# A change to a kernel

A Trainium2 kernel in raw Bass. Each change is traced through the code before it is run; then its result is given, and at the end why.

## The inputs

From the reference program:

~~~python
D_MODEL = 1024
BATCH = 1
SEQ = 256
DEPTH = 2
CHUNK = 64
N_MIXERS = 2
N_POOL_LAYERS = (DEPTH + 1) // 2
N_ATTN_LAYERS = DEPTH // 2
RMS_EPS = 1e-6
POOL_WINDOWS = (2, 4, 8, 16)
POOL_GROUPS = len(POOL_WINDOWS)
POOL_GW = D_MODEL // POOL_GROUPS
N_HEADS = 8
HEAD_DIM = 64
D_ATTN = N_HEADS * 2 * HEAD_DIM
Q_BLOCK = 128
ATTN_SCALE = HEAD_DIM ** -0.5
SUBLN_EPS = 1e-5
NEG_INF = -1e30
N_GROUPS = 4
EXPERTS_PER_GROUP = 8
N_EXPERTS = N_GROUPS * EXPERTS_PER_GROUP
TOP_K = 2
D_EXPERT = 512
DISPATCH_BLOCK = 256
kernel_name = "hybrid_pool_diffattn_hiermoe"
_drawn_inputs = setup_inputs
def setup_inputs(seed: int = 0) -> dict:
    key = jax.random.key(seed)
    ks = jax.random.split(key, 24)
    f32 = jnp.float32
    D = D_MODEL
    def nrm(k, shape, scale):
        return jax.random.normal(k, shape, f32) * scale
    return {
        "x": nrm(ks[0], (BATCH, SEQ, D), 1.0),
        "norm_mix_g": 1.0 + nrm(ks[1], (DEPTH, D), 0.02),
        "norm_ffn_g": 1.0 + nrm(ks[2], (DEPTH, D), 0.02),
        "pool_w": nrm(ks[3], (N_POOL_LAYERS, POOL_GROUPS, POOL_GW, POOL_GW), POOL_GW ** -0.5),
        "pool_scale": 1.0 + nrm(ks[4], (N_POOL_LAYERS, D), 0.02),
        "attn_wq": nrm(ks[5], (N_ATTN_LAYERS, D, D_ATTN), D ** -0.5),
        "attn_wk": nrm(ks[6], (N_ATTN_LAYERS, D, D_ATTN), D ** -0.5),
        "attn_wv": nrm(ks[7], (N_ATTN_LAYERS, D, D_ATTN), D ** -0.5),
        "attn_wo": nrm(ks[8], (N_ATTN_LAYERS, D_ATTN, D), D_ATTN ** -0.5),
        "attn_lq1": nrm(ks[9], (N_ATTN_LAYERS, HEAD_DIM), 0.1),
        "attn_lk1": nrm(ks[10], (N_ATTN_LAYERS, HEAD_DIM), 0.1),
        "attn_lq2": nrm(ks[11], (N_ATTN_LAYERS, HEAD_DIM), 0.1),
        "attn_lk2": nrm(ks[12], (N_ATTN_LAYERS, HEAD_DIM), 0.1),
        "attn_subln_g": 1.0 + nrm(ks[13], (N_ATTN_LAYERS, 2 * HEAD_DIM), 0.02),
        "moe_wg": nrm(ks[14], (DEPTH, D, N_GROUPS), D ** -0.5),
        "moe_bg": nrm(ks[15], (DEPTH, N_GROUPS), 0.01),
        "moe_we": nrm(ks[16], (DEPTH, D, N_EXPERTS), D ** -0.5),
        "moe_be": nrm(ks[17], (DEPTH, N_EXPERTS), 0.01),
        "moe_w1": nrm(ks[18], (DEPTH, N_EXPERTS, D, D_EXPERT), D ** -0.5),
        "moe_w3": nrm(ks[19], (DEPTH, N_EXPERTS, D, D_EXPERT), D ** -0.5),
        "moe_w2": nrm(ks[20], (DEPTH, N_EXPERTS, D_EXPERT, D), D_EXPERT ** -0.5),
        "final_g": 1.0 + nrm(ks[21], (D,), 0.02),
    }
def setup_inputs(seed=0):
    import zlib
    import numpy as np
    out = dict(_drawn_inputs(seed))
    spreads = {}
    factors = {'attn_lq1': 5.111,
     'attn_lk1': 8.0,
     'attn_subln_g': 10.373,
     'moe_bg': 9.282,
     'moe_be': 3.298,
     'final_g': 7.547,
     'attn_lq2': 8.0,
     'attn_lk2': 8.0}
    for name, (base, spread) in spreads.items():
        noise = np.random.default_rng([zlib.crc32(name.encode()), seed]).standard_normal(out[name].shape)
        drawn = base * np.exp(spread * noise) if base else spread * noise
        out[name] = __import__('jax').numpy.asarray(drawn.astype(out[name].dtype))
    for name, factor in factors.items():
        out[name] = (out[name] * factor).astype(out[name].dtype)
    return out
~~~

## The kernel

This version passes the check below. Parts that the changes do not touch are left out, as marked.

~~~python
import math
from contextlib import ExitStack
import numpy as np
import concourse.bass as bass
from concourse import mybir
F32 = mybir.dt.float32
I32 = mybir.dt.int32
ALU = mybir.AluOpType
ACT = mybir.ActivationFunctionType
AX = mybir.AxisListType.X
P = 128
S, D = 256, 1024
TH = S // P
KT = D // P
NH, HD = 8, 64
NG, EPG = 4, 8
NE = NG * EPG
F = 512
JT = F // P
SB = 32
NB = 2
CAP = SB * NB
PASSES = S // CAP
E4 = P // SB
# ... lines 25 to 29 left out
NGRP = NE // E4
# ... lines 31 to 35 left out
WINDOWS = (2, 4, 8, 16)
RMS_EPS, SUB_EPS = 1e-6, 1e-5
BIG = 1024.0
PEN = 1e30
LAM_INIT = 0.8 - 0.6 * math.exp(-0.3)
LW = P + S
# ... lines 42 to 53 stand in the diff
def shape_constants():
    c = np.zeros((P, C_ALL), np.float32)
    i = np.arange(P)
    c[:, C_ID:C_ID + P] = np.eye(P)
    c[:, C_U:C_U + P] = i[:, None] < i[None, :]
    c[:, C_ONE:C_ONE + P] = 1.0
    for half, at, keys in ((0, 0, P), (1, P, S)):
        q, k = i[:, None] + half * P, np.arange(keys)[None, :]
        c[:, C_DIST + at:C_DIST + at + keys] = np.where(k // 64 <= q // 64, np.abs(q - k), 1e33)
    c[:, C_IOTA:C_IOTA + CAP] = np.arange(CAP) + 1
    c[:, C_PLACE:C_PLACE + NE] = np.arange(NE) - BIG
    c[:, C_GROUP:C_GROUP + NE] = np.arange(NE) // EPG - BIG
    for g, win in enumerate(WINDOWS):
        t = np.arange(S)
# ... lines 68 to 75 stand in the diff
    with ExitStack() as ctx:
        def sb(name, shape, dt=F32):
            return ctx.enter_context(nc.sbuf_tensor(name, shape, dt))
        def sem(name):
            return ctx.enter_context(nc.semaphore(name))
        ring = sb("ring", [P, RING, CH])
        x_sb = sb("x_sb", [P, TH, D])
        h_sb = sb("h_sb", [P, TH, D])
        hT = sb("hT", [P, KT, S])
        late = sb("late", [P, 2048])
        spare = sb("spare", [P, CH])
        gain = late[:, 0:D]
        gcol = sb("gcol", [P, 3, KT])
        rrow = late[:, D:D + 2 * S].rearrange("p (a s) -> p a s", a=2)
        cst = sb("cst", [P, C_BAND])
        work = sb("work", [P, 6144])
        work2 = sb("work2", [P, 2304])
        wr = sb("wr", [P, 2, KT, NR])
        rb = sb("rb", [P, 2, NR])
# ... lines 95 to 97 left out
        W = sb("W", [P, TH, NE])
# ... lines 99 to 108 left out
        ssq, mean_x, root_x, newt_x = (small[:, c:c + 2] for c in (0, 2, 4, 6))
# ... lines 110 to 112 left out
        we_raw = work[:, 3584:4096].rearrange("p (l n) -> p l n", l=2)
        wg_raw = work2[:, 0:64].rearrange("p (l n) -> p l n", l=2)
        band = work[:, 0:len(WINDOWS) * BW]
# ... lines 116 to 130 left out
        onehot = work2[:, 0:1024].rearrange("p (u t b e s) -> p u t b e s", u=2, t=TH, b=NB, e=E4)
        gated = work2[:, 1024:1536].rearrange("p (t b e s) -> p t b e s", t=TH, b=NB, e=E4)
# ... lines 133 to 135 left out
        ps = ctx.enter_context(nc.psum_tensor("ps", [P, 8, 512], F32))
        acc = ps[:, 0:4, :].rearrange("p (t n) w -> p t n w", t=TH)
# ... lines 138 to 140 left out
        EARLY = (0, 1, 2, 3)
        LOGITS, RANKS = (5, 7), (6, 5)
# ... lines 143 to 149 left out
        s_c, s_band, s_pw, s_wraw, s_rb, s_lam = (sem(n) for n in ("s_c", "s_band", "s_pw", "s_wraw", "s_rb", "s_lam"))
# ... lines 151 to 153 left out
        gain_in, gcol_in = sem("gain_in"), sem("gcol_in")
# ... lines 155 to 158 left out
        s_wave, s_go, s_xa = sem("s_wave"), sem("s_go"), sem("s_xa")
# ... lines 160 to 165 left out
        s_x2 = sem("s_x2")
        s_h = sem("s_h")
        s_r = sem("s_r")
# ... lines 169 to 171 left out
        s_tr = sem("s_tr")
# ... lines 173 to 195 left out
        main = moe_sems("m")
# ... lines 197 to 217 left out
        def _(sp):
            def load(slot, src, signal):
# ... lines 220 to 222 left out
                sp.dma_start(dst, src).then_inc(signal, 16)
            def load_half(layer, c, half, signal):
                cols = slice(2048 * half, 2048 * half + 2048)
                sp.dma_start(ring[:, c % RING, cols], chunk_parts(layer, c // CPE, c % CPE)[:, cols]).then_inc(signal, 16)
            def row(dst, src):
                return sp.dma_start(dst, src.to_broadcast([P] + list(src.shape[1:])))
            for r, g in enumerate((norm_mix_g[0:1, :], pool_scale[0:1, :])):
                sp.dma_start(rows[32 * r:32 * r + 1, :], g).then_inc(s_rows, 16)
            for t in range(TH):
# ... lines 232 to 245 stand in the diff
            for layer in range(2):
                if layer == 1:
                    sp.dma_start(spare[:, :], chunk_parts(1, 1, CPE - 1)).then_inc(s_spare, 16)
                for slot in range(RING):
                    if layer == 1 and slot == RING - 2:
                        sp.wait_ge(s_o, NH)
                        sp.dma_start(aside[1], w2_aside[:, 2048:4096]).then_inc(s_aside, 16)
                        sp.wait_ge(s_os, NH)
                        sp.dma_start(late[:, :], chunk_parts(1, 2, CPE - 1)[:, 2048:4096]).then_inc(s_late, 16)
                    if layer == 1:
# ... lines 256 to 261 stand in the diff
                steady = CPE * BODY
                def stream(it, c):
                    e, j = divmod(c - RING, CPE)
                    sp.wait_ge(used[j], it * BODY + (layer * NE + e + 1))
                    load(c % RING, chunk_parts(layer, it * BODY + c // CPE, c % CPE), loaded[c % RING])
                for c in range(RING, steady):
                    if layer == 1 and c == LATE_C:
                        sp.wait_ge(s_half, 1)
                        load_half(1, c, 0, loaded[c % RING])
                        load_half(1, c + 1, 0, s_early)
                    elif layer == 1 and c == LATE_C + 1:
                        sp.wait_ge(used[1], NE + 1)
                        load_half(1, c, 1, loaded[c % RING])
                    elif c == LAST_C:
                        sp.wait_ge(used[(c - RING) % CPE], layer * NE + (c - RING) // CPE + 1)
                        load_half(layer, c, 0, s_first)
                        sp.wait_ge(used[(c + 1 - RING) % CPE], layer * NE + (c + 1 - RING) // CPE + 1)
# ... lines 279 to 281 left out
                        sp.wait_ge(used[(c + 2 - RING) % CPE], layer * NE + (c + 2 - RING) // CPE + 1)
# ... lines 283 to 286 left out
                if layer == 1:
                    row(gain[:, :], final_g.rearrange("(a d) -> a d", a=1)).then_inc(gain_in, 16)
                fb = more[layer]
                sp.wait_ge(s_route, layer + 1)
                most = sp.value_load(cnt[0:1, NE + NGRP:NE + NGRP + 1], min_val=0, max_val=S)
                with sp.If(most > CAP):
                    sp.wait_ge(main["y"], NE * (layer + 1))
                    with sp.Fori(0, PASSES - 1) as m:
                        with sp.If(most > CAP * m + CAP):
                            with sp.Fori(0, NE) as e:
# ... lines 297 to 299 left out
                                sp.wait_ge(fb["y"], n + 1)
                                sp.sem_inc(fb["passed"], 1)
                if layer == 0:
                    for c in range(ACH):
                        e, j = divmod(CPE * NE - RING + c, CPE)
                        sp.wait_ge(used[j], e + 1)
                        load(c, attn_parts(c), loaded[c])
                    for i, w in enumerate((lq1, lk1, lq2, lk2)):
                        row(lam4[:, i, :], w[0:1, :]).then_inc(s_lam, 16)
# ... lines 309 to 315 stand in the diff
        @block.gpsimd
        def _(pool):
            pool.wait_ge(s_wraw, 32)
            for layer in range(2):
                pool.tensor_copy(wr[:, layer, :, 0:NG], wg_raw[:, layer, :].rearrange("p (k n) -> p k n", k=KT)).then_inc(s_wr, 1)
                pool.tensor_copy(wr[:, layer, :, NG:NR], we_raw[:, layer, :].rearrange("p (k n) -> p k n", k=KT)).then_inc(s_wr, 1)
        @block.tensor
        def _(pe):
            def transposes(number, t):
                pe.wait_ge(s_x2, 2 * number + t + 1)
                if number == 1:
                    pe.wait_ge(s_xa, t + 1)
                for k in range(KT):
                    mm = pe.transpose(ps[:, 2 * t + k // 4, (k % 4) * P:(k % 4 + 1) * P],
                                      x_sb[:, t, :].rearrange("p (q k) -> p k q", k=KT)[:, k, :], ident)
                    if k % 4 == 3:
                        mm.then_inc(s_tr, 1)
            def keep_clock(products, bank):
                for _ in range(products):
                    pe.matmul(ps[:, bank, :], zero, cst[:, 0:512], start=True, stop=True)
            def broadcast(r, bank):
                p = slice(32 * r, 32 * r + 1)
                for i in range(2):
                    mm = pe.matmul(ps[:, bank + i, :], ones_row[p, :], rows[p, 512 * i:512 * (i + 1)], start=True, stop=True)
                mm.then_inc(s_bc, 1)
            def wait_hT(number, t):
                pe.wait_ge(s_hT[0], 2 * number + t + 1)
                pe.wait_ge(s_hT[1], min(2 * number + t + 1, 5))
            def logits_of(layer, number, t):
                wait_hT(number, t)
                for k in range(KT):
                    mm = pe.matmul(ps[:, LOGITS[t], 0:NR], hT[:, k, t * P:(t + 1) * P],
                                   wr[:, layer, k, :], start=(k == 0), stop=(k == KT - 1))
                mm.then_inc(s_lg, 1)
            def ranks(layer, t):
                pe.wait_ge(s_A, 2 * layer + t + 1)
                if t > 0:
                    pe.matmul(ps[:, RANKS[t], 0:NE], ones, A[:, 0, :], start=True, stop=False)
                pe.matmul(ps[:, RANKS[t], 0:NE], upper, A[:, t, :], start=(t == 0), stop=True).then_inc(s_rk, 1)
            def token_counts():
                pe.matmul(ps[:, RANKS[0], 0:NE], ones, A[:, 0, :], start=True, stop=False)
                pe.matmul(ps[:, RANKS[0], 0:NE], ones, A[:, 1, :], start=False, stop=True).then_inc(s_count, 1)
# ... lines 358 to 369 left out
            def first_blocks(layer, t):
                pe.wait_ge(s_hn, 2 * layer + t + 1)
                if t == 0:
                    pe.wait_ge(s_place0, layer + 1)
                else:
                    pe.wait_ge(main["onehot"], layer * (NGRP + 1) + 1)
                for r in range(E4):
                    for q in range(KPR):
                        kt = KPR * r + q
                        mm = pe.matmul(xg_ps(EARLY[r])[:, q, 0:P], h_sb[:, t, kt * P:(kt + 1) * P],
                                       onehot[:, 0, t].rearrange("p b e s -> p (b e s)")[:, 0:P],
                                       start=(t == 0 and q == 0), stop=(t == TH - 1), skip_group_check=True)
                    if t == TH - 1:
                        mm.then_inc(main["xg"], 1)
# ... lines 384 to 391 left out
            def group(s, g, u, placed, rounds, fullest, tokens, chunk, gates_of, first=False, last=None, short=False):
                def second_block(count, step):
                    if short:
                        return
                    if count is None:
                        step()
                    else:
                        with pe.If(count > SB):
                            step()
                def expert(k):
                    n1 = g * E4 + k + 1
                    count = None if short else tokens(k)
                    by_halves = last is not None and k == E4 - 1
                    if by_halves:
                        pe.wait_ge(s_first, 32 * (last + 1))
# ... lines 407 to 409 left out
                    w = ring[:, lo:hi + 1:hi - lo, :].rearrange("p m (k n) -> p m k n", k=KT)
                    def gate_up(b, kts):
                        for kt in kts:
                            if k == 0 and b == 0 and kt % KPR == 0:
                                pe.wait_ge(s["xgc"], rounds + (kt // KPR + 1 - E4))
                            for j in range(JT):
                                mm = pe.matmul(gu_ps[SB * j:SB * (j + 1), b, :, :], xg[:, u, kt, b, k, :],
                                               w[:, :, kt, P * j:P * (j + 1)], start=(kt == 0 and b == 0),
                                               stop=(kt == KT - 1), skip_group_check=True)
                        return mm
                    gate_up(0, range(0, 4))
                    second_block(count, lambda: gate_up(1, range(0, 4)))
                    if first and k == 0:
                        gate_up(0, range(4, 5)).then_inc(s_half, 1)
                    if by_halves:
                        for j in range(2):
                            chunk(k, j)
                    gate_up(0, range(5 if first and k == 0 else 4, 7))
                    second_block(count, lambda: gate_up(1, range(4, 8)))
                    gate_up(0, range(7, 8)).then_inc(s["gu"], 1)
                    if k == 0:
                        pe.wait_ge(s["onehot"], placed + 1)
                    else:
                        pe.wait_ge(s["xgc"], rounds + k)
                    if k == 2 and last is None:
                        pe.wait_ge(s["gtc"], gates_of)
                    gather(s["xg"], 1 - u, k)
                    if last is not None:
                        pe.wait_ge(s_g4, last * E4 + k + 1)
                        for b in range(1 if short else NB):
                            for t in range(TH):
                                mm = pe.transpose(gt4_ps[:, b, t * P:(t + 1) * P],
                                                  gated4[:, t, b, :, :].rearrange("p i s -> p (i s)"), ident)
                        mm.then_inc(s_gt4, 1)
                    elif k == E4 - 1:
                        keep_clock(FILL_LAST, 7)
                    if k == 1 and last is None:
                        pe.wait_ge(s["gated"], gates_of)
                        pe.wait_ge(s["xgc"], rounds + k + 1)
                        for b in range(1 if short else NB):
                            for t in range(TH):
                                mm = pe.transpose(gt_ps[:, b, t * P:(t + 1) * P],
                                                  gated[:, t, b, :, :].rearrange("p e s -> p (e s)"), ident)
                        mm.then_inc(s["gt"], 1)
# ... lines 454 to 457 left out
                    def down(w, b, js):
                        for j in js:
                            wj = w[j // 2][:, D * (j % 2):D * (j % 2 + 1)]
                            for i in range(4):
                                mm = pe.matmul(y_ps[SB * i:SB * (i + 1), b, :], actT[:, b, SB * j:SB * (j + 1)],
# ... lines 463 to 576 left out
            def passes(layer, most):
                fb = more[layer]
                with pe.Fori(0, PASSES - 1) as m:
                    with pe.If(most > CAP * m + CAP):
                        first_gather(fb, m * (NGRP + 1) + 1)
                        with pe.Fori(0, NGRP // 2) as pair:
                            for u in range(2):
# ... lines 584 to 587 left out
                                placed = m * (NGRP + 1) + pair * 2 + (u + 1)
                                group(fb, g, u, placed, placed * E4, lambda: None, lambda k: None, chunk, g + 1)
            pe.wait_ge(s_z, 1)
            pe.wait_ge(s_rows, 32)
            broadcast(0, 4)
            broadcast(1, 6)
            pe.wait_ge(s_h, 2)
            pe.wait_ge(s_band, 16)
# ... lines 596 to 603 stand in the diff
            for t in range(TH):
                if t == 1:
                    pe.wait_ge(s_bcc, 1)
                for g in range(4):
                    if t == 0:
                        pe.wait_ge(s_mixT[g % 2], g // 2 + 1)
                    for c in range(2):
                        mm = pe.matmul(ps[:, 4 + 2 * t + g // 2, (g % 2) * S:(g % 2 + 1) * S],
                                       mixT[:, 2 * g + c, t * P:(t + 1) * P], pw[:, g, c, :],
                                       start=(c == 0), stop=(c == 1))
                mm.then_inc(s_po, 1)
            pe.wait_ge(s_c, 16)
            pe.wait_ge(s_wr, 4)
            for t in range(TH):
# ... lines 618 to 628 stand in the diff
                u = CPE * NE // RING + 1
                def matrix(c, kt):
                    return ring[:, c + kt // 4, :].rearrange("p (k n) -> p k n", k=4)[:, kt % 4, :]
                for t in range(TH):
                    wait_hT(1, t)
                    for kt in range(KT):
                        if t == 0 and kt % 4 == 0:
                            pe.wait_ge(loaded[kt // 4], 16 * u)
                        if t == 0 and kt == KT - 2:
                            transposes(1, 1)
                        for i in range(2):
                            mm = pe.matmul(ps[:, 2 * t + i, :], hT[:, kt, t * P:(t + 1) * P],
                                           matrix(0, kt)[:, 512 * i:512 * (i + 1)], start=(kt == 0), stop=(kt == KT - 1))
                    mm.then_inc(s_vp, 1)
                pe.wait_ge(s_diag, 1)
                for t in range(TH):
                    mm = pe.matmul(ps[:, 4, t * P:(t + 1) * P], ones, diag[:, t, :], start=True, stop=True)
                mm.then_inc(s_rr, 1)
                def queries_keys(h):
# ... lines 648 to 651 left out
                    for i in range(2):
                        for kt in range(KT):
                            if h == 0 and kt % 4 == 0:
                                pe.wait_ge(loaded[2 + 2 * i + kt // 4], 16 * u)
                            mm = pe.matmul(ps[:, h % 2, i * S:(i + 1) * S], matrix(2 + 2 * i, kt)[:, h * P:(h + 1) * P],
# ... lines 657 to 731 left out
                project(1, range(5, NH - 1))
                ranks(1, 0)
                project(1, range(NH - 1, NH))
                transposes(2, 1)
# ... lines 736 to 742 stand in the diff
                experts(1)
                most = pe.value_load(cnt[0:1, NE + NGRP:NE + NGRP + 1], min_val=0, max_val=S)
                with pe.If(most > CAP):
                    passes(1, most)
            most = pe.value_load(cnt[0:1, NE + NGRP:NE + NGRP + 1], min_val=0, max_val=S)
# ... lines 748 to 753 left out
        def _(act_e):
            chain = [0]
            def norm(count, t, squares=None):
                squares = h_sb[:, t, :] if squares is None else squares
                tokens = x_sb[:, t, :]
                if count == 0:
# ... lines 760 to 765 stand in the diff
                one = slice(t, t + 1)
                act_e.activation(squares, tokens, ACT.Square, accum_out=ssq[:, one]).then_inc(s_ssq, 1)
                act_e.wait_ge(s_ssq, 2 * count + t + 1)
                chain[0] += 1
                act_e.activation(root_x[:, one], ssq[:, one], ACT.Ln, scale=1.0 / D, bias=eps_x).then_inc(s_a, 1)
                act_e.wait_ge(s_a, chain[0])
                act_e.activation(root_x[:, one], root_x[:, one], ACT.Exp, scale=-0.5).then_inc(s_root, 1)
            def copy_hT(number, t):
                act_e.wait_ge(s_tr, 4 * number + 2 * t + 1)
                for k in range(4):
                    ins = act_e.mul(hT[:, k, t * P:(t + 1) * P], ps[:, 2 * t, k * P:(k + 1) * P], hT_gain(number)[:, k:k + 1])
                ins.then_inc(s_hT[1], 1)
            def with_gain(layer, u, r, bank, cols):
                for q in range(KPR):
                    kt = KPR * r + q
                    ins = act_e.mul(xg[:, u, kt].rearrange("p b e s -> p (b e s)")[:, cols], xg_ps(bank)[:, q, cols],
                                    gcol[:, 1 + layer, kt:kt + 1])
                return ins
            def gathered(s, layer, u, r, number, bank=4):
                act_e.wait_ge(s["xg"], number)
                with_gain(layer, u, r, bank, slice(0, NB * P)).then_inc(s["xgc"], 1)
# ... lines 787 to 799 left out
            def group(s, layer, g, u, rounds, gates, gates_of, last=False):
                for k in range(E4):
                    n1 = g * E4 + (k + 1)
                    act_e.wait_ge(s["gu"], n1)
                    act_e.activation(sg[:, 0, :, :], gu_ps[:, :, gates(k), :], ACT.Exp, scale=-1.0).then_inc(s["exp"], 1)
                    gathered(s, layer, 1 - u, k, rounds + k + 1)
                    if last:
                        act_e.wait_ge(s_gt4, layer * E4 + k + 1)
                        act_e.copy(gateT[:, :, :], gt4_ps).then_inc(s_gtc4, 1)
                        continue
                    if k == 1:
                        act_e.wait_ge(s["gt"], gates_of)
                        act_e.copy(gateT[:, :, :], gt_ps).then_inc(s["gtc"], 1)
                    act_e.wait_ge(s["y"], n1)
                    for i in (2, 3):
                        ins = act_e.copy(y[SB * k:SB * (k + 1), :, 256 * i:256 * (i + 1)],
                                         y_ps[SB * i:SB * (i + 1), :, :])
                    ins.then_inc(s["yc_a"], 1)
            def experts(layer):
                first_blocks_gathered(layer)
                with act_e.Fori(0, ITERS) as it:
                    for gg in range(GPB):
                        group(main, layer, it * GPB + (layer * NGRP + gg), gg % 2,
                              it * (GPB * E4) + (layer * (NGRP + 1) + gg + 1) * E4,
                              lambda k, gg=gg: int(swapped(gg * E4 + k)), layer * (NGRP - 1) + gg + 1, gg == NGRP - 1)
                fb = more[layer]
                most = act_e.value_load(cnt[0:1, NE + NGRP:NE + NGRP + 1], min_val=0, max_val=S)
                with act_e.If(most > CAP):
                    with act_e.Fori(0, PASSES - 1) as m:
                        with act_e.If(most > CAP * m + CAP):
                            first_gathered(fb, layer, m * ((NGRP + 1) * E4))
                            with act_e.Fori(0, NGRP // 2) as pair:
                                for u in range(2):
                                    group(fb, layer, m * NGRP + pair * 2 + u, u, (m * (NGRP + 1) + pair * 2 + (u + 1)) * E4, lambda k: 0, m * NGRP + pair * 2 + (u + 1))
            def route(layer):
                act_e.wait_ge(s_dg, 2 * layer + 1)
# ... lines 836 to 841 stand in the diff
                norm(0, t)
# ... lines 843 to 848 stand in the diff
                act_e.copy(mixT[:, 2 * g:2 * g + 2, :], ps[:, g, :].rearrange("p (m s) -> p m s", m=2))\
                     .then_inc(s_mixT[1], 1)
            def normalise_tokens(layer, t):
                act_e.wait_ge(s_r, 4 * layer + t + 1)
                act_e.mul(h_sb[:, t, :].rearrange("p (k q) -> p k q", k=KT),
                          x_sb[:, t, :].rearrange("p (q k) -> p k q", k=KT), root_x[:, t:t + 1]).then_inc(s_hn, 1)
            act_e.wait_ge(gcol_in, 48)
            norm(1, 0, work[:, 0:D])
# ... lines 857 to 864 left out
            for t in range(TH):
                act_e.copy(x_sb[:, t, 512:1024], acc[:, t, 1, :]).then_inc(s_xa, 1)
            for t in range(TH):
                copy_hT(1, t)
                act_e.wait_ge(s_xa, t + 1)
                norm(2, t)
            for t in range(TH):
                act_e.wait_ge(s_vp, t + 1)
                act_e.wait_ge(s_r, 2 + t + 1)
                act_e.mul(v_sb[:, t, 0:512], ps[:, 2 * t, :], root_x[:, t:t + 1]).then_inc(s_vs[1], 1)
# ... lines 875 to 892 left out
            def exponentials(h):
                act_e.wait_ge(s_m, 4 * (h + 1))
                for c in range(2):
                    for t, cols in ((0, slice(0, P)), (1, slice(P, LW))):
                        at = 440 + 8 * (h % 2) + 2 * c + t
                        act_e.activation(prob[:, h % 2, c, cols], prob[:, h % 2, c, cols], ACT.Exp,
                                         bias=small[:, at:at + 1], accum_out=small[:, at + 4:at + 5]).then_inc(s_ex, 1)
            def copy_output(h):
                act_e.wait_ge(s_oT, h + 1)
                act_e.copy(qT[:, h, :], ps[:, 5 + h % 2, S:2 * S]).then_inc(s_oTc, 1)
# ... lines 903 to 912 left out
            for t in range(TH):
                norm(3, t, work[:, 4608:4608 + D])
                normalise_tokens(1, t)
# ... lines 916 to 922 stand in the diff
            def then(ins):
                chain[0] += 1
                ins.then_inc(s_v, 1)
                ve.wait_ge(s_v, chain[0])
            def newton(root, mean, factor):
                if root.shape[1] == 1:
                    then(ve.scalar_tensor_tensor(factor, root, mean, root, ALU.mult, ALU.mult))
                else:
                    then(ve.tensor_tensor(factor, root, root, ALU.mult))
                    then(ve.tensor_tensor(factor, factor, mean, ALU.mult))
                then(ve.scalar_tensor_tensor(root, factor, 1.5, root, ALU.add, ALU.mult))
            def root(count, t):
                one = slice(t, t + 1)
                ve.wait_ge(s_ssq, 2 * count + t + 1)
                then(ve.tensor_scalar(mean_x[:, one], ssq[:, one], -0.5 / D, -0.5 * RMS_EPS, ALU.mult, ALU.add))
                ve.wait_ge(s_root, 2 * count + t + 1)
                newton(root_x[:, one], mean_x[:, one], newt_x[:, one])
            def norm(count, t, g):
# ... lines 941 to 948 stand in the diff
                ins.then_inc(s_hT[0], 1)
            def token_factor(count, t):
                root(count, t)
                ve.sem_inc(s_r, 1)
            def sm(at, *shape):
                n = int(np.prod(shape))
                v = small[:, at:at + n]
# ... lines 956 to 962 left out
            def choose(layer, t):
# ... lines 964 to 970 left out
                if layer == 0 and t == 0:
                    ve.wait_ge(s_rb, 64)
# ... lines 973 to 975 left out
                ins = ve.tensor_scalar(dg, L[:, 0:NG], gtop, None, ALU.subtract)
# ... lines 977 to 1021 left out
            def place(s, gl, u):
                for t in range(TH):
                    ins = ve.tensor_tensor(onehot[:, u, t, :, :, :],
# ... lines 1025 to 1027 left out
                ins.then_inc(s["onehot"], 1)
            def gate_rows(s, n1, blocks, m):
# ... lines 1030 to 1035 left out
                ve.tensor_tensor(sg[:, 3, b, :], sg[:, 2, b, :], gu_ps[:, b, m, :], ALU.mult).then_inc(s["gh"], 1)
                ve.wait_ge(s["gh"], n1)
                ve.tensor_tensor(act[:, b, :], sg[:, 3, b, :], gu_ps[:, b, 1 - m, :], ALU.mult).then_inc(s["act"], 1)
                ve.wait_ge(s["act"], n1)
                for i in range(blocks):
# ... lines 1041 to 1056 stand in the diff
                        for t in range(TH):
                            ins = ve.tensor_tensor(gated4[:, t, :, :, :],
                                                   onehot[:, u, t, :, k, :].unsqueeze(2).to_broadcast([P, NB, 4, SB]),
                                                   W[:, t, bass.ds(gl * E4 + k, 1)].unsqueeze(1).unsqueeze(3)
                                                   .to_broadcast([P, NB, 4, SB]), ALU.mult)
                        ins.then_inc(s_g4, 1)
                    count = tokens(k)
                    if count is None:
                        gate_rows(s, n1, NB, gates(k))
                    else:
                        with ve.If(count > SB):
# ... lines 1068 to 1073 stand in the diff
                        ve.tensor_copy(y4[:, 1, :], y_ps[:, 1, :]).then_inc(s["yc_a"], 1)
                        continue
                    for i in (0, 1):
                        ins = ve.tensor_copy(y[SB * k:SB * (k + 1), :, 256 * i:256 * (i + 1)],
                                             y_ps[SB * i:SB * (i + 1), :, :])
# ... lines 1079 to 1086 stand in the diff
                            return ve.value_load(cnt[0:1, bass.ds(it * BODY + (gg * E4 + k), 1)], min_val=0, max_val=S)
# ... lines 1088 to 1094 stand in the diff
                    with ve.Fori(0, PASSES - 1) as m:
                        with ve.If(most > CAP * m + CAP):
                            ve.tensor_scalar(R[:, :, 0:NE], R[:, :, 0:NE], -float(CAP), None, ALU.add).then_inc(fb["shift"], 1)
                            ve.wait_ge(fb["shift"], m + 1)
                            place(fb, 0, 0)
                            with ve.Fori(0, NGRP // 2) as pair:
                                for u in range(2):
                                    g = pair * 2 + u
                                    group(fb, m * NGRP + g, g, u, m * (NGRP + 1) + g + 1, lambda k: None, lambda k: 0)
                                    ve.wait_ge(fb["sc"], ACC * (m * NGRP + g + 1))
# ... lines 1105 to 1107 left out
            def residual(t, done, before):
                for i in range(2):
                    ve.wait_ge(done, before + 2 * t + i + 1)
                    xs = x_sb[:, t, 512 * i:512 * (i + 1)]
                    ins = ve.tensor_tensor(xs, xs, ps[:, 2 * t + i, :], ALU.add)
                ins.then_inc(s_x2, 1)
# ... lines 1114 to 1127 left out
            for t in range(TH):
# ... lines 1129 to 1131 left out
                ve.tensor_tensor(x_sb[:, t, :], x_sb[:, t, :], h_sb[:, t, :], ALU.add).then_inc(s_x2, 1)
            ve.wait_ge(gcol_in, 48)
            ve.wait_ge(s_c, 16)
# ... lines 1135 to 1145 left out
            for t in range(TH):
                ve.tensor_copy(x_sb[:, t, 0:512], acc[:, t, 0, :]).then_inc(s_x2, 1)
            for t in range(TH):
                copy_hT(1, t)
                token_factor(2, t)
                ins = ve.tensor_scalar(diag[:, t, :], ident, root_x[:, t:t + 1], None, ALU.mult)
            ins.then_inc(s_diag, 1)
            for t in range(TH):
                ve.wait_ge(s_vp, t + 1)
                ve.tensor_scalar(v_sb[:, t, 512:1024], ps[:, 2 * t + 1, :], root_x[:, t:t + 1], None, ALU.mult)\
                  .then_inc(s_vs[0], 1)
# ... lines 1157 to 1163 stand in the diff
            ve.sem_inc(s_ls, 1)
            ve.wait_ge(s_le, 1)
            lam = small[:, 436:437]
            then(ve.tensor_tensor(lam, small[:, 434:435], small[:, 435:436], ALU.subtract))
            then(ve.tensor_scalar(lam, lam, LAM_INIT, None, ALU.add))
            then(ve.tensor_scalar(subg[:, :], subg[:, :], 1.0 - LAM_INIT, None, ALU.mult))
# ... lines 1170 to 1173 left out
            def logits(h):
                ve.wait_ge(s_S, h + 1)
                for c in range(2):
                    ve.scalar_tensor_tensor(prob[:, h % 2, c, :], dist, -(2.0 ** (-8.0 * (h + 1) / NH)),
                                            ps[:, 2 + c, 0:LW], ALU.mult, ALU.add).then_inc(s_L, 1)
                ve.wait_ge(s_L, 2 * (h + 1))
                for c in range(2):
                    for t, cols in ((0, slice(0, P)), (1, slice(P, LW))):
                        at = 440 + 8 * (h % 2) + 2 * c + t
                        ve.tensor_reduce(small[:, at:at + 1], prob[:, h % 2, c, cols], AX, ALU.max, negate=True)\
                          .then_inc(s_m, 1)
            def weights(h):
                ve.wait_ge(s_ex, 4 * (h + 1))
                at = 444 + 8 * (h % 2)
# ... lines 1188 to 1190 left out
                for t, cols in ((0, slice(0, P)), (1, slice(P, LW))):
                    ins = ve.tensor_scalar(prob[:, h % 2, 1, cols], prob[:, h % 2, 1, cols], r[:, 2 + t:3 + t], None, ALU.mult)
# ... lines 1193 to 1198 left out
            def normalise(h):
# ... lines 1200 to 1203 left out
                for t in range(TH):
                    ins = ve.scalar_tensor_tensor(h_sb[:, t, h * P:(h + 1) * P], ps[:, 5 + h % 2, t * P:(t + 1) * P],
                                                  small[:, 464 + t:465 + t], subg[:, :], ALU.mult, ALU.mult)
                ins.then_inc(s_os, 1)
# ... lines 1208 to 1216 left out
            for t in range(TH):
                residual(t, s_wo, 0)
                copy_hT(2, t, 1 - t)
                token_factor(3, t)
                choose(1, t)
                rank(1, t)
            count_tokens(1)
# ... lines 1224 to 1235 stand in the diff
def kernel(**inputs):
    import concourse.bacc as bacc
    from concourse.bass_utils import run_bass_kernel_spmd
    nc = bacc.Bacc("TRN2", target_bir_lowering=False, num_devices=1, dynamic_dma_scratch_size=1024)
    arrays, args = {}, []
    for name in _INS + ["consts"]:
        a = shape_constants() if name == "consts" else np.ascontiguousarray(inputs[name])
# ... lines 1243 to 1248 left out
~~~

## The check

Each version is built for the chip and then run in the instruction-level simulator with its race detector on. The run must end, and the outputs must be finite and agree with the reference within bounds. A version can fail by a data race, a semaphore race, a deadlock, NaN or inf, wrong values, a read of memory that it has not written, or a refusal by the build. The simulator fills memory that was never written with NaN and refuses most reads of bytes that still belong to an earlier tile. The race detector takes semaphore waits and drains, with what follows from them, as order. Queue order serves between TensorE's matmuls and transposes, except in the row-tile case below; on another engine it does not order a compute instruction's write after an earlier compute instruction's read, whatever the distance. It also counts as data races, when nothing orders them, two engines on one PSUM bank and 32-partition quadrant, reads included; two matmuls from different row tiles of one tiling mode into one bank and quadrant; and two Pool instructions in which different Q7 cores both read or both write the same 16 partitions, the cores being counted from each operand's start partition. A wait on an engine's compute instruction covers its earlier compute instructions. Most reads of SBUF or PSUM bytes last written under another tensor's name are refused, padding included.

## Change 1, to the kernel above

~~~diff
--- before.py
+++ after.py
@@ -42,12 +42,13 @@
 NR = NG + NE
 assert GPB % 2 == 0 and NGRP % 2 == 0
 assert (CPE * NE) % RING == 0 and ACH % RING == 0 and (CPE * BODY) % RING == 0
-C_ID, C_U, C_ONE, C_DIST = 0, P, 2 * P, 3 * P
-C_IOTA = C_DIST + LW
+C_ID, C_U, C_ONE, C_IOTA = 0, P, 2 * P, 3 * P
 C_PLACE = C_IOTA + CAP
 C_GROUP = C_PLACE + NE
-C_BAND = C_GROUP + NE
-BW = S + P
+C_DIST = C_GROUP + NE
+C_BAND = C_DIST + LW
+BH = P + max(WINDOWS)
+BW = BH + P
 C_ALL = C_BAND + len(WINDOWS) * BW
 FILL_LAST = 1
 FILL_NEXT = 3
@@ -68,8 +69,8 @@
         lag = t[None, :] - t[:, None]
         band = ((lag >= 0) & (lag < win)) / np.minimum(t + 1, win)[None, :] - (lag == 0)
         at = C_BAND + g * BW
-        c[:, at:at + S] = band[:P]
-        c[:, at + S:at + BW] = band[P:, P:]
+        c[:, at:at + BH] = band[:P, :BH]
+        c[:, at + BH:at + BW] = band[P:, P:]
     return c
 def build(nc, x, norm_mix_g, norm_ffn_g, pool_w, pool_scale, wq, wk, wv, wo, lq1, lk1, lq2, lk2, subln_g,
           moe_wg, moe_bg, moe_we, moe_be, moe_w1, moe_w3, moe_w2, final_g, consts, out):
@@ -232,14 +233,7 @@
                 sp.dma_start(x_sb[:, t, :], x[0, t * P:(t + 1) * P, :]).then_inc(s_x[t], 16)
             sp.dma_start(band, consts[:, C_BAND:C_ALL]).then_inc(s_band, 16)
             sp.dma_start(pw, pool_w[0].rearrange("g (c p) d -> p g c d", p=P)).then_inc(s_pw, 16)
-            sp.dma_start(cst[:, :], consts[:, 0:C_BAND]).then_inc(s_c, 16)
-            for i, g in enumerate((norm_mix_g[1, :], norm_ffn_g[0, :], norm_ffn_g[1, :])):
-                sp.dma_start(gcol[:, i, :], g.rearrange("(p k) -> p k", k=KT)).then_inc(gcol_in, 16)
-            sp.dma_start(wg_raw, moe_wg.rearrange("l (p k) n -> p l (k n)", k=KT)).then_inc(s_wraw, 16)
-            sp.dma_start(we_raw, moe_we.rearrange("l (p k) n -> p l (k n)", k=KT)).then_inc(s_wraw, 16)
-            for layer in range(2):
-                row(rb[:, layer, 0:NG], moe_bg[layer:layer + 1, :]).then_inc(s_rb, 16)
-                row(rb[:, layer, NG:NR], moe_be[layer:layer + 1, :]).then_inc(s_rb, 16)
+            sp.dma_start(cst[:, 0:C_DIST], consts[:, 0:C_DIST]).then_inc(s_c, 16)
             used = (main["gu"], main["gu"], main["y"])
             w2_aside = chunk_parts(1, 0, CPE - 1)
             attn_used = ((s_vp, 2), (s_vp, 2), (s_q, NH), (s_q, NH), (s_q, NH), (s_q, NH), (s_wo, 4), (s_wo, 4))
@@ -256,6 +250,8 @@
                         sp.wait_ge(*attn_used[slot])
                     c = slot + RING if layer == 1 and slot in (ASIDE_C, SPARE_C) else slot
                     load(slot, chunk_parts(layer, c // CPE, c % CPE), loaded[slot])
+                if layer == 0:
+                    sp.dma_start(cst[:, C_DIST:C_BAND], consts[:, C_DIST:C_BAND]).then_inc(s_lam, 16)
                 if layer == 1:
                     sp.wait_ge(s_lg, 4)
                     sp.dma_start(aside[0], w2_aside[:, 0:2048]).then_inc(s_aside, 16)
@@ -309,7 +305,10 @@
                     row(subg[:, :], subln_g[0:1, :]).then_inc(s_lam, 16)
             for t in range(TH):
                 for i in range(2):
-                    sp.wait_ge(s_h, 2 + 2 * t + i + 1)
+                    if (t, i) == (TH - 1, 1):
+                        sp.wait_ge(s_xa, TH + 1)
+                    else:
+                        sp.wait_ge(s_h, 2 + 2 * t + i + 1)
                     cols = slice(512 * i, 512 * (i + 1))
                     sp.dma_start(out[0, t * P:(t + 1) * P, cols], h_sb[:, t, cols]).then_inc(s_out, 16)
             sp.wait_ge(s_out, 64)
@@ -596,8 +595,10 @@
             for m in range(KT):
                 at = (m // 2) * BW
                 o = ps[:, m // 2, (m % 2) * S:(m % 2 + 1) * S]
-                pe.matmul(o, h_sb[:, 0, m * P:(m + 1) * P], band[:, at:at + S], start=True, stop=False)
-                mm = pe.matmul(o[:, P:S], h_sb[:, 1, m * P:(m + 1) * P], band[:, at + S:at + BW], start=False, stop=True)
+                pe.matmul(o[:, 0:BH], h_sb[:, 0, m * P:(m + 1) * P], band[:, at:at + BH], start=(m % 2 == 0), stop=False,
+                          skip_group_check=True)
+                mm = pe.matmul(o[:, P:S], h_sb[:, 1, m * P:(m + 1) * P], band[:, at + BH:at + BW], start=False, stop=True,
+                               skip_group_check=True)
                 if m % 2 == 1:
                     mm.then_inc(s_mix, 1)
             pe.wait_ge(s_pw, 16)
@@ -618,11 +619,14 @@
                 transposes(0, t)
             for t in range(TH):
                 logits_of(0, 0, t)
-            for t in range(TH):
-                ranks(0, t)
-                if t == TH - 1:
-                    token_counts()
-                first_blocks(0, t)
+            keep_clock(1, 4)
+            ranks(0, 0)
+            keep_clock(1, 4)
+            first_blocks(0, 0)
+            keep_clock(1, 4)
+            ranks(0, 1)
+            token_counts()
+            first_blocks(0, 1)
             experts(0)
             def second_layer():
                 transposes(1, 0)
@@ -736,7 +740,7 @@
                 keep_clock(1, 4)
                 logits_of(1, 2, 1)
                 first_blocks(1, 0)
-                keep_clock(1, 4)
+                keep_clock(2, 4)
                 ranks(1, 1)
                 token_counts()
                 first_blocks(1, 1)
@@ -760,6 +764,8 @@
                     act_e.wait_ge(s_x[t], 16)
                 elif count == 4:
                     act_e.wait_ge(s_go, 2)
+                    if t == 1:
+                        act_e.wait_ge(s_x2, 7)
                     tokens = acc[:, t, :, :].rearrange("p i n -> p (i n)")
                 else:
                     act_e.wait_ge(s_x2, 2 * (count - 1) + t + 1)
@@ -836,6 +842,10 @@
                 act_e.activation(small[:, 400:408], small[:, 408:416], ACT.Exp).then_inc(s_eg, 1)
                 act_e.wait_ge(s_dg, 2 * layer + 2)
                 act_e.activation(small[:, 416:418], small[:, 418:420], ACT.Exp).then_inc(s_eg, 1)
+            for i, g in enumerate((norm_mix_g[1, :], norm_ffn_g[0, :], norm_ffn_g[1, :])):
+                act_e.dma_start(gcol[:, i, :], g.rearrange("(p k) -> p k", k=KT)).then_inc(gcol_in, 16)
+            act_e.dma_start(wg_raw, moe_wg.rearrange("l (p k) n -> p l (k n)", k=KT)).then_inc(s_wraw, 16)
+            act_e.dma_start(we_raw, moe_we.rearrange("l (p k) n -> p l (k n)", k=KT)).then_inc(s_wraw, 16)
             act_e.preload_act_table_set("natural_log_exp_and_others")
             act_e.wait_ge(s_z, 1)
             for t in range(TH):
@@ -843,6 +853,10 @@
             def copy_gain(number, dst, bank):
                 act_e.wait_ge(s_bc, number)
                 act_e.copy(dst, ps[:, bank:bank + 2, :].rearrange("p a b -> p (a b)")).then_inc(s_bcc, 1)
+            for layer in range(2):
+                for cols, bias in ((slice(0, NG), moe_bg), (slice(NG, NR), moe_be)):
+                    act_e.dma_start(rb[:, layer, cols], bias[layer:layer + 1, :].to_broadcast([P, cols.stop - cols.start]))\
+                         .then_inc(s_rb, 16)
             copy_gain(2, gain[:, :], 6)
             for g in (1, 3):
                 act_e.wait_ge(s_mix, g + 1)
@@ -916,7 +930,9 @@
             route(1)
             experts(1)
             for t in range(TH):
-                norm(4, t)
+                norm(4, t, work[:, 4608:4608 + D])
+            act_e.wait_ge(s_r, 7)
+            act_e.mul(h_sb[:, 1, 512:D], h_sb[:, 1, 512:D], root_x[:, 1:2]).then_inc(s_xa, 1)
         @block.vector
         def _(ve):
             chain = [0]
@@ -941,8 +957,8 @@
                 root(count, t)
                 ve.scalar_tensor_tensor(h_sb[:, t, :], x_sb[:, t, :], root_x[:, t:t + 1], g, ALU.mult, ALU.mult).then_inc(s_h, 1)
             def copy_hT(number, t, first=1):
-                ve.wait_ge(s_tr, 4 * number + 2 * t + 2)
                 for i in range(first, 2):
+                    ve.wait_ge(s_tr, 4 * number + 2 * t + i + 1)
                     ins = ve.tensor_tensor(hT[:, 4 * i:4 * i + 4, t * P:(t + 1) * P],
                                            ps[:, 2 * t + i, :].rearrange("p (k s) -> p k s", k=4),
                                            hT_gain(number)[:, 4 * i:4 * i + 4].unsqueeze(2).to_broadcast([P, 4, P]), ALU.mult)
@@ -1041,16 +1057,10 @@
                     ins = ve.transpose(actT[:, i, :].rearrange("p (q s) -> p q s", q=JT),
                                        act[:, i, :].rearrange("p (i q) -> p q i", q=JT))
                 ins.then_inc(s["actT"], 1)
-            def group(s, g, gl, u, placed, tokens, gates, last=None):
+            def group(s, g, gl, u, placed, tokens, gates, last=None, clear=None):
                 ve.wait_ge(s["xg"], placed * E4)
                 place(s, gl + 1, 1 - u)
                 ve.wait_ge(s["onehot"], placed)
-                for t in range(0 if last is not None else TH):
-                    ins = ve.tensor_tensor(gated[:, t, :, :, :], onehot[:, u, t, :, :, :],
-                                           W[:, t, bass.ds(gl * E4, E4)].unsqueeze(1).unsqueeze(3).to_broadcast([P, NB, E4, SB]),
-                                           ALU.mult)
-                if last is None:
-                    ins.then_inc(s["gated"], 1)
                 for k in range(E4):
                     n1 = g * E4 + (k + 1)
                     if last is not None:
@@ -1068,6 +1078,15 @@
                             gate_rows(s, n1, NB, gates(k))
                         with ve.Else():
                             gate_rows(s, n1, 1, gates(k))
+                    if k == 0 and last is None:
+                        for t in range(TH):
+                            ins = ve.tensor_tensor(gated[:, t, :, :, :], onehot[:, u, t, :, :, :],
+                                                   W[:, t, bass.ds(gl * E4, E4)].unsqueeze(1).unsqueeze(3)
+                                                   .to_broadcast([P, NB, E4, SB]), ALU.mult)
+                        ins.then_inc(s["gated"], 1)
+                    if k == 1 and clear is not None:
+                        ve.wait_ge(s["xgc"], clear)
+                        then(ve.memset(ps[:, 0:4, :], 0.0))
                     ve.wait_ge(s["y"], n1)
                     if last is not None:
                         ve.tensor_copy(y4[:, 0, :], y_ps[:, 0, :]).then_inc(s["yc_v"], 1)
@@ -1079,8 +1098,6 @@
                     ins.then_inc(s["yc_v"], 1)
             def experts(layer):
                 gates(layer)
-                ve.wait_ge(main["xgc"], (layer * (NGRP + 1) + 1) * E4)
-                then(ve.memset(ps[:, 0:4, :], 0.0))
                 with ve.Fori(0, ITERS) as it:
                     for gg in range(GPB):
                         def tokens(k, gg=gg):
@@ -1088,7 +1105,7 @@
                         group(main, it * GPB + (layer * NGRP + gg), it * GPB + gg, gg % 2,
                               it * GPB + (layer * (NGRP + 1) + gg + 1), tokens,
                               lambda k, gg=gg: int(swapped(gg * E4 + k)),
-                              layer if gg == NGRP - 1 else None)
+                              layer if gg == NGRP - 1 else None, (layer * (NGRP + 1) + 1) * E4 if gg == 0 else None)
                 fb = more[layer]
                 most = ve.value_load(cnt[0:1, NE + NGRP:NE + NGRP + 1], min_val=0, max_val=S)
                 with ve.If(most > CAP):
@@ -1157,7 +1174,7 @@
             ve.wait_ge(s_rr, 1)
             then(ve.tensor_scalar(rrow[:, 0, :], ps[:, 4, 0:S], HD ** -0.5, None, ALU.mult))
             then(ve.tensor_copy(rrow[:, 1, :], ps[:, 4, 0:S]))
-            ve.wait_ge(s_lam, 80)
+            ve.wait_ge(s_lam, 96)
             for i in range(2):
                 then(ve.tensor_tensor(small[:, 700:764], lam4[:, 2 * i, :], lam4[:, 2 * i + 1, :], ALU.mult))
                 then(ve.tensor_reduce(small[:, 432 + i:433 + i], small[:, 700:764], AX, ALU.add))
@@ -1224,12 +1241,17 @@
             experts(1)
             ve.wait_ge(gain_in, 16)
             sums_done(1)
-            for t in range(TH):
-                root(4, t)
-                for i in range(2):
-                    cols = slice(512 * i, 512 * (i + 1))
-                    ve.scalar_tensor_tensor(h_sb[:, t, cols], acc[:, t, i, :], root_x[:, t:t + 1], gain[:, cols],
-                                            ALU.mult, ALU.mult).then_inc(s_h, 1)
+            halves = [slice(512 * i, 512 * (i + 1)) for i in range(2)]
+            for i, cols in enumerate(halves):
+                ins = ve.tensor_tensor(h_sb[:, 1, cols], acc[:, 1, i, :], gain[:, cols], ALU.mult)
+            ins.then_inc(s_x2, 1)
+            ve.wait_ge(s_x2, 7)
+            root(4, 0)
+            for i, cols in enumerate(halves):
+                ve.scalar_tensor_tensor(h_sb[:, 0, cols], acc[:, 0, i, :], root_x[:, 0:1], gain[:, cols],
+                                        ALU.mult, ALU.mult).then_inc(s_h, 1)
+            token_factor(4, 1)
+            ve.tensor_scalar(h_sb[:, 1, halves[0]], h_sb[:, 1, halves[0]], root_x[:, 1:2], None, ALU.mult).then_inc(s_h, 1)
 _INS = ["x", "norm_mix_g", "norm_ffn_g", "pool_w", "pool_scale", "attn_wq", "attn_wk", "attn_wv", "attn_wo",
         "attn_lq1", "attn_lk1", "attn_lq2", "attn_lk2", "attn_subln_g", "moe_wg", "moe_bg", "moe_we", "moe_be",
         "moe_w1", "moe_w3", "moe_w2", "final_g"]
~~~

### Trace

1. The hunks in order.
 - Constants: dist moves behind group, and the band tile becomes BH+P wide.
 - `shape_constants`: the band is stored as 144+128 columns.
 - SP head: cst is split; the gcol, wraw and rb loads leave SP.
 - SP layer 0: the dist DMA now signals `s_lam`.
 - SP tail: the last output quarter waits `s_xa`.
 - PE pool: narrower band matmuls and new start flags in banks 0-3.
 - PE layer 0: ranks and blocks unrolled with `keep_clock(1, 4)`; layer 1 gets 2 products.
 - ACT `norm(4)`: t=1 waits `s_x2` 7.
 - ACT queue: gcol, wraw and rb DMAs.
 - ACT tail: squares go to work, then a final mul on h_sb.
 - VE `copy_hT`: a wait per bank.
 - VE `group`: gated moves after the k=0 `gate_rows`; the memset of banks 0-3 moves to k=1 of group 0.
 - VE: `s_lam` 96, and a new final norm.

2. Constants: C_IOTA=384, C_PLACE=384+64=448, C_GROUP=480, C_DIST=512. `keep_clock` reads `cst[:, 0:512]`, exactly the part loaded under `s_c`. Does any printed `keep_clock` read the late dist part? No, because the boundary is 512.

3. Band: BH=128+16=144, BW=272. The widest window is 16, so token 127 reaches column 142; `band[:P, 144:]` is zero and nothing is lost. The four tiles use 1088 columns of work, fewer than before.

4. Pool matmuls in one bank, m=0: start=True writes columns 0..143 and clears the bank's bits. The second matmul on 128..255 adds on 128..143 and overwrites 144..255, whose bits are clear. For m=1, start=False lands on 256..399, whose bits are still clear, so it overwrites; then 384..511 adds on 384..399 and overwrites the rest. Would stale bits in the odd half spoil the sum? The Trainium skill's PSUM page says a first_mm matmul clears the whole 2 KiB bank over the quadrants written, and all 128 partitions are written. Banks 0..3 (m=0..7) go alike.

5. `s_lam`: the dist DMA gives 16, four lam rows 64, subg 16; the sum is 96, and VE waits for 96, the full total, so no partial count can pass. `logits(h)` is the printed reader of dist and stands after that wait on the same engine. SP issues the dist DMA after the layer-0 ring loads, with no new wait.

6. ACT DMAs: gcol 3×16=48 against waits of 48; `s_wraw` 2×16=32 against the Pool's 32; `s_rb` 4×16=64 against 64. All waits are at the full total. Each is a plain HWDGE copy with no cast. `rb[:, layer, cols]` has 4 or 32 columns and the broadcast shapes match. Nothing earlier on ACT touches these bytes.

7. `keep_clock(1, 4)` in layer 0: who reads bank 4 then? Pool output t=0 sat in banks 4 and 5. `transposes(0, t)` waits `s_x2` 1 and 2, incremented by VE after the pool result is consumed, and the clocks come after `logits_of`. LOGITS uses 5 and 7, RANKS 6 and 5, first blocks 0..3. Bank 4 has no reader until a gather rewrites it on PE. `zero` is ready (`s_z`), and cst too (`s_c`). The unrolled order equals the old loop order.

8. `copy_hT`: PE increments `s_tr` once per bank, so i=0 needs 4n+2t+1 and i=1 4n+2t+2. For n=2, t=1, first=0, VE reads bank 2 after count 11 and bank 3 after 12, while PE writes bank 3 during the former; the banks differ. For first=1 the count is the old one. Old readers of hT precede the transposes on PE, so the earlier count still covers them.

9. Gated: now written after `gate_rows` at k=0 and before the wait on y. Cycle? PE waits `gated` at k=1; VE reaches it after gu of k=0, already incremented in `expert(0)`, and ACT's exp, which follows gu. No cycle. Write after PE's read of the previous gated: VE waited `xg` ≥ placed*4 at the top, whose last increment is the gather at k=3, after the k=1 transposes. Overwriting onehot[u] after gated's reads is covered by VE's own gh and act waits at k=1.

10. Memset: `clear` is (layer*9+1)*4, that is 4 and 40, so ACT has drained the early blocks in banks 0..3. It would repeat if the loop had several trips, but `gg == NGRP - 1` as the last group implies one trip covering all groups. Does PE accumulate into banks 0..3 before k=1 of group 0? Group 0's scatter contracts over y, stacked at rows `SB * k` for four experts, so it needs the k=3 copies, signalled by yc_v and yc_a. VE's yc_v of k=3 follows the memset, which `then` waits for. The chunk body, and the place where x enters acc, are left out; the printed lines show no earlier write.

11. Final norm counts. `s_x2`: 2 + 2 + 2 = 6, then VE's h_sb[:,1] products make 7. ACT t=0 squares banks 0,1 while VE reads banks 2,3. VE then waits `s_ssq` 9 in `root(4, 0)`, so ACT has finished banks 0,1 before VE reads them; ACT t=1 reads banks 2,3 only after 7. No shared bank at one time.

12. `s_r`: 2+2+2=6, and `token_factor(4, 1)` makes 7, after Newton's waits; ACT waits 7. ACT scales columns 512..1023, VE 0..511, disjoint. `s_xa`: 2 from the x copies, 3 from the mul; SP waits 3. `s_h`: 2+2+1=5; SP waits 3, 4, 5. The result is acc*gain*root in either order.

13. Squares into `work[:, 4608:5632]` after `s_go` 2: `norm(3)` uses the same scratch. What experts keep there is in left-out lines, but `s_go` signals the finished sums. The t=1 square follows ACT's `s_ssq` wait of t=0. h_sb no longer takes squares, so VE's early products are not clobbered.

14. Weighing: counters, banks and constants close. The riskiest access is the delayed memset of `ps[:, 0:4, :]`, closed by the `then` before the k=3 yc_v; the hidden chunk leaves some doubt there, as does scratch reuse. The forecast is a pass.

Verdict before the run: it passes the check (chance of passing: 77 in 100).

### Result

The version passed the check.

## Why change 1 passed

A near version failed with a semaphore race:

~~~text
SemaphoreRace: PE (I-640) waits for semaphore $111 s_c >= 16, which can be met by SP (I-58) (incremented it to 16) and also by SP (I-67) (incremented it to 32): on hardware the wait may pass after either.
~~~

From that version to this one (the hunks that bear on the fault; 6 others are left out):

~~~diff
--- before.py
+++ after.py
@@ -252,5 +252,5 @@
                     load(slot, chunk_parts(layer, c // CPE, c % CPE), loaded[slot])
                 if layer == 0:
-                    sp.dma_start(cst[:, C_DIST:C_BAND], consts[:, C_DIST:C_BAND]).then_inc(s_c, 16)
+                    sp.dma_start(cst[:, C_DIST:C_BAND], consts[:, C_DIST:C_BAND]).then_inc(s_lam, 16)
                 if layer == 1:
                     sp.wait_ge(s_lg, 4)
@@ -1167,6 +1175,5 @@
             then(ve.tensor_scalar(rrow[:, 0, :], ps[:, 4, 0:S], HD ** -0.5, None, ALU.mult))
             then(ve.tensor_copy(rrow[:, 1, :], ps[:, 4, 0:S]))
-            ve.wait_ge(s_lam, 80)
-            ve.wait_ge(s_c, 32)
+            ve.wait_ge(s_lam, 96)
             for i in range(2):
                 then(ve.tensor_tensor(small[:, 700:764], lam4[:, 2 * i, :], lam4[:, 2 * i + 1, :], ALU.mult))
~~~

The easiest place to break was the split of `cst`. The constants now arrive in two DMAs: `cst[:, 0:C_DIST]` raises `s_c` and `cst[:, C_DIST:C_BAND]` raises `s_lam`. Each semaphore is then waited on only at its full total. `s_c` has one increment of 16 against `pe.wait_ge(s_c, 16)` and `ve.wait_ge(s_c, 16)`. `s_lam` has 16 + 4×16 + 16 = 96 against `ve.wait_ge(s_lam, 96)`, which stands before `logits(h)`, the printed reader of `dist`.

The near version put the second DMA on `s_c` and had VE wait `s_lam` 80 and `s_c` 32. Its message names PE's wait for `s_c` >= 16, which I-58 (to 16) and I-67 (to 32) can both meet. No printed SP wait separates the two issues. The two hunks that move the second increment to `s_lam` and its wait to 96 take that away.

The deciding rule comes from the message: a wait that either of two DMAs can meet may pass after either, and is refused when the second's increment is ordered neither after the wait nor after the first's increment. The Trainium skill's DMA page gives the chip's reason: with two DMAs in flight on one semaphore, the later one's early engine completions can fill the count before the first has landed. That was not run on hardware here.

The trace in hindsight. The forecast was right. Step 5 decided it: 16 + 64 + 16 = 96, waited at the full total. Step 6 recounts likewise: 48, 32, 64. Steps 10 to 12 hold too: clear values 4 and 40, `s_x2` 7, `s_r` 7, `s_xa` 3. Step 5 did not say why the second DMA may not share `s_c`; the near run does. Step 7 (the pool result's consumer), step 10 (the `chunk` body and where x enters `acc`) and step 13 (work scratch) rested partly on left-out lines. The pass settles those three doubts for the simulator's check only.

To carry over. When one DMA load is split in two, give the later part a semaphore on which every wait asks for the full total, or check that its increment is ordered after each earlier wait on the shared semaphore or after the increments which that wait counts.
